# A change to a kernel

A Trainium2 kernel in raw Bass. Each change is traced through the code before it is run; then its result is given, and at the end why.

## The inputs

From the reference program:

~~~python
D_MODEL = 1024
BATCH = 1
SEQ = 512
DEPTH = 1
GRID_W = 64
CTX_LEN = 256
NORM_EPS = 1e-6
N_MOD = 6
MLA_HEADS = 8
MLA_NOPE = 64
MLA_ROPE = 32
MLA_V = 64
MLA_Q_LORA = 256
MLA_KV_LORA = 128
ROPE_BASE = 10000.0
Q_BLOCK = 128
S5_WIDTH = 512
S5_GROUP = 16
S5_GROUPS = S5_WIDTH // S5_GROUP
S5_STATE = 64
S5_DT_MIN = 0.001
S5_DT_MAX = 0.1
HY_WIDTH = 512
HY_ORDER = 2
HY_BANDS = 16
HY_POS_DIM = 1 + 2 * HY_BANDS
HY_FILTER_HIDDEN = 64
HY_FILTER_OUT = HY_ORDER * 2 * HY_WIDTH
HY_DECAY_TARGET = 1e-2
HY_DECAY_SHORT = 0.3
HY_DECAY_LONG = 1.5
HY_DECAY_SHIFT = 0.05
N_BRANCH = 3
D_FF = -(-8 * D_MODEL // (3 * 256)) * 256
OFF_CQ = 0
OFF_CKV = OFF_CQ + MLA_Q_LORA
OFF_KR = OFF_CKV + MLA_KV_LORA
OFF_S5 = OFF_KR + MLA_ROPE
OFF_HY = OFF_S5 + S5_WIDTH
OFF_GATE = OFF_HY + 3 * HY_WIDTH
IN_WIDTH = OFF_GATE + N_BRANCH * D_MODEL
kernel_name = "hybrid_mla_s5_hyena_prefix_dit"
~~~

The reference program's inputs, by name, type and shape:

~~~text
x: float32 [1, 512, 1024]
c: float32 [1, 1024]
ctx: float32 [1, 256, 1024]
c_ctx: float32 [1024]
ada_w: float32 [1, 1024, 6144]
ada_b: float32 [1, 6144]
norm_mix: float32 [1, 1024]
w_in: float32 [1, 1024, 5536]
mla_q_norm: float32 [1, 256]
mla_w_uq: float32 [1, 256, 768]
mla_kv_norm: float32 [1, 128]
mla_w_ukv: float32 [1, 128, 1024]
s5_lam_re: float32 [1, 2, 32, 64]
s5_lam_im: float32 [1, 2, 32, 64]
s5_log_dt: float32 [1, 2, 32]
s5_b_re: float32 [1, 2, 32, 64, 16]
s5_b_im: float32 [1, 2, 32, 64, 16]
s5_c_re: float32 [1, 2, 32, 16, 64]
s5_c_im: float32 [1, 2, 32, 16, 64]
s5_d: float32 [1, 512]
s5_w_glu: float32 [1, 512, 512]
hy_conv_w: float32 [1, 3, 1536]
hy_conv_b: float32 [1, 1536]
hy_f_w1: float32 [1, 33, 64]
hy_f_b1: float32 [1, 64]
hy_f_w2: float32 [1, 64, 64]
hy_f_b2: float32 [1, 64]
hy_f_w3: float32 [1, 64, 2048]
hy_f_freq: float32 [1, 64]
hy_bias: float32 [1, 2, 512]
w_branch_mla: float32 [1, 512, 1024]
w_branch_s5: float32 [1, 512, 1024]
w_branch_hy: float32 [1, 512, 1024]
w_out: float32 [1, 1024, 1024]
norm_ffn: float32 [1, 1024]
ffn_w_gu: float32 [1, 1024, 5632]
ffn_w_down: float32 [1, 2816, 1024]
final_norm: float32 [1024]
~~~

## The kernel

This version passes the check below. Parts that the changes do not touch are left out, as marked.

~~~python
from contextlib import ExitStack
import concourse.bass as bass
from concourse import mybir
F32 = mybir.dt.float32
F32R = mybir.dt.float32r
ACT = mybir.ActivationFunctionType
ALU = mybir.AluOpType
AX = mybir.AxisListType
P = 128
D = 1024
KD = D // P
T = 512
TT = T // P
TC = 256
# ... lines 15 to 21 left out
SCALE = float(QK) ** -0.5
G, GC, ST = 32, 16, 64
PAIRS = G // 2
L = 8
NCX, NCC = T // L, TC // L
NCH = NCX + NCC
W5 = 512
HC = 256
# ... lines 30 to 39 left out
C_ID, C_EYE16, C_GS, C_ALT, C_E9, C_K = 0, 128, 144, 148, 276, 285
C_N = C_K + NCH
# ... lines 42 to 52 left out
def build(nc, a, scratch, out):
    base = (nc.sbuf_base + 31) // 32 * 32
    ctx = ExitStack()
    with ctx:
        def sem(name):
            return ctx.enter_context(nc.semaphore(name))
# ... lines 59 to 71 left out
        def bank(b, n=512, o=0):
            return PS[:, 512 * b + o:512 * b + o + n]
        K = 1024
        r = Region(0, 14 * K)
        cst = r("cst", [P, C_N])
        ident = cst[:, C_ID:C_ID + P]
# ... lines 78 to 85 left out
        rs = r("rs", [P, 3, 6, 16])
        altr = r("altr", [P, P], F32R)
# ... lines 88 to 93 stand in the diff
        whi = [r(f"whi{i}", [P, 1024], F32R) for i in range(RING)]
        wlo = [r(f"wlo{i}", [P, 1024], F32R) for i in range(RING)]
        r = Region(62 * K, 94 * K)
        h_hi = r("h_hi", [P, KD, T], F32R)
        h_lo = r("h_lo", [P, KD, T], F32R)
# ... lines 99 to 105 stand in the diff
        U = r("U", [P, G, P])
        r = Region(Z + 81 * K, Z + 97 * K)
# ... lines 108 to 116 left out
        xt = r("xt", [P, TT + TTC, D])
        ada = [r(f"ada{i}", [P, KD, P]) for i in range(3)]
        sq0 = r("sq0", [P, D])
        r = Region(a_at, Z + 81 * K)
        us = r("us", [P, KT, W5])
        uch = r("uch", [NCH, L, W5])
        uch2 = r("uch2", [NCH, G, L, GC])
# ... lines 124 to 240 left out
        x2t = r("x2t", [P, TT, D])
# ... lines 242 to 247 left out
        bank_free = [sem(f"bank_free{b}") for b in range(8)]
# ... lines 249 to 251 left out
        s_phase = sem("phase")
        s_act, s_dve, s_dvx = sem("act_chain"), sem("dve_chain"), sem("dve_for_others")
        ld = {n: sem("in_" + n) for n in ("small", "x", "ctx", "rope", "uch", "kfilt", "kread", "s5", "ytok",
                                          "hyp", "w3", "win", "hyb", "x2", "fnorm", "out")}
        mm = {n: sem("pe_" + n) for n in ("vec", "ada", "xT", "s5in", "uT", "proj", "nT", "q", "att", "merge",
                                          "s5", "glu", "hy", "out", "norm", "up", "down", "end")}
        s = {n: sem("s_" + n) for n in (
            "silu", "vc", "s5a", "sq", "var", "sqrt", "xh", "htmp", "hth", "htl", "mod", "us", "zn", "ntmp", "nth", "ntl",
            "qrope", "krope", "av", "rc", "diag", "oatt", "aqk", "exp", "max", "pTh", "oun", "oth", "otl", "sig", "s5row", "s5col",
# ... lines 261 to 267 stand in the diff
        def wcols(w, k0, kt, c0, n):
            return w[k0 * P:(k0 + kt) * P, c0:c0 + n].rearrange("(k p) n -> p k n", p=P)
# ... lines 270 to 280 left out
        def merge_chunks(j):
            for m in range(KD):
                add(wcols(a["w_in"], 0, KD, O_GATE + j * D + m * P, P), KD, P)
# ... lines 284 to 295 left out
        for src, hi_, lo_ in ((a["dft_cos"], fc_hi, fc_lo), (a["dft_sin"], fs_hi, fs_lo)):
            for i in range(2):
                add(wcols(src, 2 * i, 2, 0, T), 2, T, "const",
# ... lines 299 to 319 left out
        ends = {}
        taken = {}
        counts = {}
        def close(ins, which, name):
            counts[which] = counts.get(which, 0) + 1
            ins.then_inc(mm[which], 1)
            ends[name] = (mm[which], counts[which])
        def wait(eng, at):
            eng.wait_ge(at[0], at[1])
        block = ctx.enter_context(nc.Block())
        @block.tensor
        def _(pe):
            nxt = [0]
            def open_(b, name):
                if uses[b]:
                    pe.wait_ge(bank_free[b], uses[b])
                uses[b] += 1
                taken[name] = (bank_free[b], uses[b])
# ... lines 338 to 359 left out
            def phase_end(k):
                pe.drain().then_inc(s_phase, 1)
                pe.wait_ge(s_phase, 3 * k)
            pe.wait_ge(ld["small"], 16 * NSMALL)
# ... lines 364 to 424 left out
            for i in range(4):
# ... lines 426 to 434 left out
                        close(ins, "proj", ("z", t))
# ... lines 436 to 451 stand in the diff
                for t in range(TT):
                    ins = pe.transpose(bank(k, P, t * P), ztok[:, t, k * P:(k + 1) * P], ident)
                close(ins, "nT", ("nT", k))
            for k in range(2):
                open_(2 + k, ("nT", 2 + k))
# ... lines 457 to 462 stand in the diff
            for t in range(TT):
                for hf in range(2):
                    b = 4 + (2 * t + hf) % 4
                    open_(b, ("q", t, hf))
                    for k, w in enumerate((w0, w1)):
                        q = qnT_hi[:, k, t * P:(t + 1) * P], qnT_lo[:, k, t * P:(t + 1) * P]
# ... lines 469 to 476 stand in the diff
                    ins = pe.transpose(bank(part, P, (t - t0) * P)[0:ROPE], krtok[:, t, :], ident)
# ... lines 478 to 541 left out
            def hyena_setup(step):
                if step in (1, 4):
                    if step == 1:
                        pe.wait_ge(ld["hyp"], 16 * NHYP)
# ... lines 546 to 550 left out
            def s5_setup(step):
                if step == 0:
                    pe.wait_ge(ld["s5"], 16 * NS5)
# ... lines 554 to 560 left out
                elif step == 2:
                    pe.wait_ge(s["s5row"], 1)
                    open_(0, "s5row")
                    for i in range(4):
                        ins = pe.transpose(bank(0, NPD, i * NPD), row[:, 8 + i, :], cst[0:NPD, C_ID:C_ID + NPD])
                    close(ins, "s5", "s5row")
            def merge(j, x, ready, between=None):
                for m in range(KD):
# ... lines 569 to 583 left out
                    close(ins, "merge", ("branch", j, m))
                    ends[("chunk", c)] = ends[("branch", j, m)]
# ... lines 586 to 592 stand in the diff
                pe.wait_ge(s["Hs"], 2 * (q + 1))
                b = 1 + half
                open_(b, ("Y", q, half))
                for j in range(4):
                    gl, g2 = 2 * j + half, half
                    o = PS[0:NCX, 512 * b + P * j:512 * b + P * (j + 1)]
                    sl = slice(64 * g2, 64 * g2 + 64)
                    pe.matmul(o, U[:, 8 * q + gl, NCC:NCC + NCX], Mt[:, gl, :], start=True, stop=False)
# ... lines 601 to 606 left out
            for q in range(4):
# ... lines 608 to 628 left out
                for part in range(2):
                    for d in range(2):
# ... lines 631 to 633 left out
                        for j in range(4):
                            for g2 in range(2):
                                o = PS[64 * g2:64 * g2 + 64, 512 * b + NCH * j:512 * b + NCH * (j + 1)]
                                c0 = 0 if d == 0 else NCC
                                ins = pe.matmul(o, WT[:, part, 4 * d + j, 64 * g2:64 * g2 + 64],
                                                U[:, 8 * q + 2 * j + g2, c0:c0 + NCH], start=True, stop=True)
# ... lines 640 to 645 left out
                ada_turned(5 + 2 * q, 0, False)
                taken["ada1"] = taken[("adaT", 4)]
# ... lines 648 to 665 stand in the diff
                ends[("chunk", c)] = ends[("glu", m)]
            merge(1, (o_hi, o_lo), HEADS + 4, hyena_setup)
            pe.wait_ge(s["alt"], 2)
            def taps(it, t):
                if t == 0:
                    pe.wait_ge(s["hid"], 2)
                    pe.wait_ge(ld["w3"], 16 * (it + 1))
# ... lines 673 to 682 left out
            for n in range(12):
                if n == 8:
                    for _ in range(4):
                        cc, _w = chunk()
                        assert chunks[cc][3] == "const"
# ... lines 688 to 719 left out
            for it, (half, o) in enumerate(CONVS):
# ... lines 721 to 760 left out
                else:
                    for i in range(2):
                        b = 6 + i
                        open_(b, ("c", it, i))
                        cs, cs2 = slice(i * P, (i + 1) * P), slice(HC + i * P, HC + (i + 1) * P)
# ... lines 766 to 774 left out
            pe.wait_ge(ld["x2"], 16)
# ... lines 776 to 814 left out
            pe.wait_ge(s["atl"], FT)
# ... lines 816 to 830 left out
            assert nxt[0] == len(chunks)
        @block.scalar
        def _(act):
            chain = [0]
            settled = [True]
            def after():
                if not settled[0]:
                    act.drain()
                settled[0] = False
                return act
            at = [0]
            def link(ins):
                chain[0] += 1
                ins.then_inc(s_act, 1)
                act.wait_ge(s_act, chain[0])
                settled[0] = True
            def split_to(c1):
                while at[0] <= min(c1, len(chunks) - 1):
                    c = at[0]
                    at[0] += 1
                    _, kt, n, kind, dest = chunks[c]
# ... lines 852 to 857 left out
                    else:
                        o = whi[i][:, 0:kt * n]
                        if c >= RING and chunks[c - RING][3] != "const":
                            wait(act, ends[("chunk", c - RING)])
                    after().activation(o, raw[i][:, 0:kt * n], ACT.Copy).then_inc(s_hi, 1)
            def phase_end(k):
                act.drain().then_inc(s_phase, 1)
# ... lines 865 to 870 stand in the diff
            act.wait_ge(ld["ctx"], 16)
            for t in range(KT):
                link(after().activation(sq0[:, :], xt[:, t, :], ACT.Square, accum_out=rs[:, 0, 0, t:t + 1]))
            act.drain().then_inc(s["sq"], 1)
            act.wait_ge(s["var"], 1)
            after().activation(rs[:, 0, 2, 0:KT], rs[:, 0, 1, 0:KT], ACT.Sqrt).then_inc(s["sqrt"], 1)
            def ada_rows(g, b):
# ... lines 878 to 880 left out
                copy(tmp[g % 2][0:2, :], bank(b)[0:2]).then_inc(bank_free[b], 1)
# ... lines 882 to 884 left out
            for j in range(2 * KD):
# ... lines 886 to 888 left out
                copy(o, tmp[j % 2][:, 0:TC if x else T]).then_inc(s["hth"], 1)
            split_to(22)
            for t in range(KT):
                wait(act, ends[("us", t)])
                copy(us[:, t, :], bank(t)).then_inc(bank_free[t], 1)
            act.wait_ge(ld["uch"], 16 * KT)
            copy(uch2[:, :, :, :], uch[:, :, :].rearrange("c s (g m) -> c g s m", g=G)).then_inc(s["us"], 1)
            split_to(23)
            for t in range(KT):
                wait(act, ends[("z", t)])
                if t < TT:
                    link(after().activation(sq1[:, :], bank(t, QL), ACT.Square, accum_out=rs[:, 1, 0, t:t + 1]))
# ... lines 901 to 929 stand in the diff
                copy(kT_hi[NOPE:QK, k0:k0 + n], bank(part, n)[0:ROPE]).then_inc(s["aqk"], 1)
            def head_in(h):
                wait(act, ends[("qT", h)])
                copy(qT_hi[:, :], bank(0)[0:QK]).then_inc(s["aqk"], 1)
                for part, (k0, n) in enumerate(((0, T), (T, TC))):
                    wait(act, ends[("k", h, part)])
                    copy(kT_hi[0:NOPE, k0:k0 + n], bank(1 + part, n)[0:NOPE]).then_inc(s["aqk"], 1)
            def weighted(h):
                rows = slice(64 * (h % 2), 64 * (h % 2) + 64)
                act.wait_ge(s["oatt"], h + 1)
                copy(o_hi[rows, h // 2, :], tmp[2][rows, :]).then_inc(s["oth"], 1)
            head_in(0)
            for h in range(HEADS):
                for t in range(TT):
                    i = TT * h + t
                    act.wait_ge(s["max"], i + 1)
                    after().activation(prob[:, t, :], bank(4 + 2 * (t % 2), KEYS), ACT.Exp, bias=mx[:, 2 * i + 1:2 * i + 2],
                                       scale=SCALE, accum_out=den[:, 0, h, t:t + 1])\
# ... lines 948 to 953 left out
                for t in range(TT):
                    ins = after().activation(tmp[0][:, t * P:(t + 1) * P], ident, ACT.Copy, scale=den[:, 1, h, t:t + 1])
                ins.then_inc(s["diag"], 1)
                for kt in range(KT):
                    wait(act, ends[("pT", h, kt)])
                    o = pTa_hi[:, kt, :] if kt < 4 else pTb_hi[:, kt - 4, :]
                    copy(o, bank((4, 6, 0)[kt % 3])).then_inc(s["pTh"], 1)
# ... lines 961 to 963 left out
                copy(tmp[1][:, :], bank(1)).then_inc(bank_free[1], 1)
# ... lines 965 to 970 left out
            def s5_setup(step):
                if step == 0:
                    act.wait_ge(ld["s5"], 16 * NS5)
                    after().activation(dt2[:, :], dt2[:, :], ACT.Exp).then_inc(s["s5c"], 1)
                elif step == 1:
                    for part, dst in enumerate((ctr, cti)):
                        for hf in range(2):
                            b = 4 + 2 * part + hf
                            wait(act, ends[("ct", part, hf)])
                            src = bank(b)[0:ST].rearrange("p (a g n) -> p a g n", g=2, n=GC)
                            for g2 in range(2):
                                ins = after().activation(dst[64 * g2:64 * g2 + 64, 16 * hf:16 * hf + 16, :],
                                                         src[:, :, g2, :], ACT.Copy, scale=1.0 - 2.0 * part)
# ... lines 984 to 998 left out
            def merged_hi(m):
                act.wait_ge(s["mg"], m + 1)
                copy(m_hi[:, m, :], merged[:, m, :]).then_inc(s["mh"], 1)
            def merge(j, c0, between=None):
                for m in range(KD):
# ... lines 1004 to 1007 left out
                    after().activation(tmp[m % 2][:, :], bank(2 * (m % 4)), ACT.Sigmoid).then_inc(bank_free[2 * (m % 4)], 1)
# ... lines 1009 to 1015 stand in the diff
                    act.wait_ge(s["Hs"], 2 * (q - 1))
                after().activation(tsin2[q % 2][:, :, :], ang_s[:, :, :], ACT.Sin)
                after().activation(tcos2[q % 2][:, :, :], ang_c[:, :, :], ACT.Sin).then_inc(s["trig"], 1)
            def s5_out(q, half):
                wait(act, ends[("Y", q, half)])
                if half == 0 and q:
                    act.wait_ge(ld["ytok"], 16 * TT * q)
                src = bank(1 + half)[0:NCX].rearrange("c (g t n) -> c g t n", g=4, t=L)
                o = Y2[:, :, :].rearrange("c t (g two n) -> c two g t n", g=4, two=2)[:, half]
                for g in range(4):
                    ins = copy(o[:, g], src[:, g])
                ins.then_inc(bank_free[1 + half], 1)
                wait(act, taken[("Y", q, half)])
                if half == 1:
                    for t in range(TT):
                        act.dma_start(y5tok[:, t, q * P:(q + 1) * P], Y2[16 * t:16 * t + 16, :, :])\
                            .then_inc(ld["ytok"], 16)
            trig(0)
            for q in range(4):
                for part in range(2):
                    for d in range(2):
                        b = 4 + 2 * part + d
                        wait(act, ends[("WT", q, part, d)])
                        copy(WT[:, part, 4 * d:4 * d + 4, :].rearrange("p a n -> p (a n)"), bank(b))\
# ... lines 1040 to 1046 left out
                act.dma_start(scratch[q], K2[:, :, :].rearrange("p l n -> p (l n)")).then_inc(ld["kfilt"], 16)
                act.wait_ge(ld["kfilt"], 16 * (q + 1))
                for st in range(L):
                    act.dma_start(Mt[GC * st:GC * (st + 1), :, :],
                                  scratch[q].rearrange("(g m) c -> m g c", m=GC)[:, :, (7 - st) * GC:(15 - st) * GC])\
                        .then_inc(ld["kread"], 16)
# ... lines 1053 to 1056 left out
            for k in range(4):
# ... lines 1058 to 1060 left out
                copy(yg_hi[:, k, :], yg[:, k, :]).then_inc(s["gth"], 1)
            split_to(78)
            for m in range(4):
# ... lines 1064 to 1066 left out
                copy(o_hi[:, m, :], yg[:, m, :]).then_inc(s["oth"], 1)
# ... lines 1068 to 1070 left out
            def taps_hi(it, t):
                n = TT * it + t
                act.wait_ge(s["hs"], n + 1)
                copy(ybuf[it][0][:, t, :], tmp[t % 2][:, :]).then_inc(s["hsh"], 1)
# ... lines 1075 to 1080 left out
            def tokens_out(n):
                wait(act, ends[("ht", n)])
                part, half, i = n // 4, n % 4 // 2, n % 2
                src = bank(6 + n % 2).rearrange("p (t c) -> p t c", t=TT)
                cs = slice(i * P, (i + 1) * P)
                if part == 0:
                    copy(u_hi[half][:, :, cs], src).then_inc(s["zt"], 1)
                else:
                    copy(g1t[half][:, :, cs], src).then_inc(bank_free[6 + n % 2], 1)
# ... lines 1090 to 1104 left out
            for it, (half, o) in enumerate(CONVS):
# ... lines 1106 to 1113 left out
                for j in range(4):
                    act.wait_ge(s["yt"], 4 * it + j + 1)
                    copy(y_hi[:, j, :], tmp[j % 2][:, :]).then_inc(s["yth"], 1)
# ... lines 1117 to 1119 left out
                if o == 0:
                    for t in range(TT):
                        act.wait_ge(s["ut"], TT * half + t + 1)
                        copy(u_hi[half][:, t, :], tmp[t % 2][:, 0:HC]).then_inc(s["uth"], 1)
                else:
                    for i in range(2):
                        act.wait_ge(s["oun"], 4 + 2 * half + i + 1)
                        copy(e_hi[:, 2 * half + i, :], tmp[i][:, :]).then_inc(s["oth"], 1)
            merge(2, 111, lambda m: m and merged_hi(m - 1))
            merged_hi(KD - 1)
            for k in range(KD):
                wait(act, ends[("x2T", k)])
                act.wait_ge(s["ml"], k + 1)
                copy(xT[:, k, :], bank(4 + k % 4)).then_inc(bank_free[4 + k % 4], 1)
            for m in range(KD):
                split_to(127 + m + 2)
                wait(act, taken[("wo", m)])
# ... lines 1137 to 1147 stand in the diff
                if f >= 3:
                    act.wait_ge(s["atl"], f - 2)
                elif f == 0:
                    act.wait_ge(s["h2l"], KD)
# ... lines 1152 to 1171 stand in the diff
            settled = [True]
            def after():
                if not settled[0]:
                    dve.drain()
                settled[0] = False
                return dve
            at = [0]
            def link(ins):
                chain[0] += 1
                ins.then_inc(s_dve, 1)
                dve.wait_ge(s_dve, chain[0])
                settled[0] = True
            def tt(o, x, y, op):
                return after().tensor_tensor(o, x, y, op)
            def low(o, x, hi_):
                return after().tensor_tensor(o, x, hi_.bitcast(F32), ALU.subtract)
            def split_to(c1):
                while at[0] <= min(c1, len(chunks) - 1):
                    c = at[0]
                    at[0] += 1
                    _, kt, n, kind, dest = chunks[c]
# ... lines 1193 to 1198 left out
            def phase_end(k):
                dve.drain().then_inc(s_phase, 1)
                dve.wait_ge(s_phase, 3 * k)
            def refine(v, sq, r_, t_, o):
                link(after().reciprocal(r_, sq))
# ... lines 1204 to 1217 left out
            dve.wait_ge(s["sq"], 1)
            link(after().tensor_scalar(rs[:, 0, 1, 0:KT], rs[:, 0, 0, 0:KT], 1.0 / D, EPS, ALU.mult, ALU.add))
            dve.drain().then_inc(s["var"], 1)
            dve.wait_ge(s["sqrt"], 1)
            refine(rs[:, 0, 1, 0:KT], rs[:, 0, 2, 0:KT], rs[:, 0, 3, 0:KT], rs[:, 0, 4, 0:KT], rs[:, 0, 5, 0:KT])
            for t in range(KT):
                after().tensor_scalar(xt[:, t, :], xt[:, t, :], rs[:, 0, 5, t:t + 1], None, ALU.mult).then_inc(s["xh"], 1)
# ... lines 1225 to 1241 left out
            for j in range(2 * KD):
# ... lines 1243 to 1249 left out
                dve.drain().then_inc(s["htmp"], 1)
# ... lines 1251 to 1254 left out
            for t in range(KT):
                dve.wait_ge(s["sq"], t + 2)
                o = 0 if t < TT else 256
                after().tensor_copy(ztok[:, t, o:416], bank(t, 416 - o, o)).then_inc(bank_free[t], 1)
            link(after().tensor_scalar(rs[:, 1, 1, 0:TT], rs[:, 1, 0, 0:TT], 1.0 / QL, EPS, ALU.mult, ALU.add))
            link(after().tensor_scalar(rs[:, 1, 1, TT:10], rs[:, 1, 0, TT:10], 1.0 / KVL, EPS, ALU.mult, ALU.add))
            dve.drain().then_inc(s["var"], 1)
            dve.wait_ge(s["sqrt"], 2)
            refine(rs[:, 1, 1, 0:10], rs[:, 1, 2, 0:10], rs[:, 1, 3, 0:10], rs[:, 1, 4, 0:10], rs[:, 1, 5, 0:10])
            for t in range(KT):
                wait(dve, taken[("z", t)])
                if t < TT:
# ... lines 1267 to 1273 stand in the diff
                o, hi_ = ((qnT_lo[:, 0, :], qnT_hi[:, 0, :]), (qnT_lo[:, 1, :], qnT_hi[:, 1, :]),
                          (kvT_lo[:, 0:T], kvT_hi[:, 0:T]), (kvT_lo[:, T:KEYS], kvT_hi[:, T:KEYS]))[i]
                low(o, tmp[i % 2][:, 0:TC if i == 3 else T], hi_).then_inc(s["ntl"], 1)
            for i in range(4):
# ... lines 1278 to 1283 left out
                dve.drain().then_inc(s["ntmp"], 1)
# ... lines 1285 to 1295 left out
            dve.wait_ge(ld["rope"], 16)
# ... lines 1297 to 1302 left out
            shape4 = [P, TT, HEADS, 16]
# ... lines 1304 to 1310 stand in the diff
                dve.wait_ge(s["aqk"], part + 1)
# ... lines 1312 to 1320 left out
            def weighted(h):
                rows = slice(64 * (h % 2), 64 * (h % 2) + 64)
# ... lines 1323 to 1326 left out
                dve.drain().then_inc(s["oatt"], 1)
            def weighted_low(h):
                rows = slice(64 * (h % 2), 64 * (h % 2) + 64)
# ... lines 1330 to 1332 left out
            for h in range(HEADS):
                for t in range(TT):
                    i = TT * h + t
                    wait(dve, ends[("s", h, t)])
                    link(after().tensor_reduce(mx[:, 2 * i:2 * i + 1], bank(4 + 2 * (t % 2), KEYS), AX.X, ALU.max))
# ... lines 1338 to 1360 left out
            def angles(q):
# ... lines 1362 to 1373 left out
                dve.drain().then_inc(s["angle"], 1)
            def s5_setup(step):
# ... lines 1376 to 1382 left out
                if step == 0:
                    dve.wait_ge(ld["s5"], 16 * NS5)
# ... lines 1385 to 1391 left out
                    dve.drain().then_inc(s["s5a"], 1)
# ... lines 1393 to 1396 left out
                elif step == 1:
# ... lines 1398 to 1409 left out
                    dve.drain().then_inc(s["s5row"], 1)
                elif step == 2:
# ... lines 1412 to 1420 left out
                    dve.drain().then_inc(s["s5a"], 1)
                elif step == 4:
# ... lines 1423 to 1437 left out
                    dve.drain().then_inc(s["s5r"], 1)
                elif step == 6:
                    angles(0)
            def hyena_setup(step):
                if step == 1:
                    dve.wait_ge(ld["hyp"], 16 * NHYP)
                    after().tensor_copy(altr[:, :], cst[:, C_ALT:C_ALT + P]).then_inc(s["alt"], 1)
                    after().tensor_copy(alt_row[:, :], hrnd[0:1, :]).then_inc(s["alt"], 1)
                    dve.wait_ge(s["alt"], 2)
                elif step in (2, 5):
# ... lines 1448 to 1453 left out
                    dve.drain().then_inc(s["hya"], 1)
            def merge(j, c0, between=None):
                for m in range(KD):
# ... lines 1457 to 1464 left out
                        wait(dve, taken[("branch", j, m)])
                        link(tt(merged[:, m, :], merged[:, m, :], tmp[2][:, :], ALU.add))
# ... lines 1467 to 1473 stand in the diff
                    gl = slice(16 * d + 4 * q, 16 * d + 4 * q + 4)
                    ds = slice(4 * d, 4 * d + 4)
                    sl = slice(7, None, -1) if d == 0 else slice(0, 8)
                    sh = [P, 4, 8, GC]
                    pr = lpr[:, gl, sl].unsqueeze(3).to_broadcast(sh)
                    pi = lpi[:, gl, sl].unsqueeze(3).to_broadcast(sh)
                    br = bbr[:, gl, :].unsqueeze(2).to_broadcast(sh)
                    bi = bbi[:, gl, :].unsqueeze(2).to_broadcast(sh)
# ... lines 1482 to 1489 left out
                    dve.drain().then_inc(s["pm"], 1)
# ... lines 1491 to 1493 left out
                if q:
                    dve.wait_ge(ld["kfilt"], 16 * q)
# ... lines 1496 to 1498 left out
                link(after().scalar_tensor_tensor(K2[:, 7, :], cst[:, C_EYE16:C_EYE16 + GC], vc1[:, dcol:dcol + 1],
# ... lines 1500 to 1503 left out
                for d in range(2):
                    gl0 = 16 * d + 4 * q
                    ds = slice(4 * d, 4 * d + 4)
# ... lines 1507 to 1552 left out
            for k in range(4):
                dve.wait_ge(s["gth"], k + 1)
                low(yg_lo[:, k, :], yg[:, k, :], yg_hi[:, k, :]).then_inc(s["gtl"], 1)
# ... lines 1556 to 1562 left out
            def taps_out(it, t):
# ... lines 1564 to 1566 left out
                dve.wait_ge(ld["win"], 16 * (n + 1))
# ... lines 1568 to 1572 left out
                if t == 0:
                    dve.wait_ge(ld["hyb"], 16 * (it + 1))
# ... lines 1575 to 1580 left out
            for n in range(12):
# ... lines 1582 to 1589 left out
                if 1 <= n <= 4:
                    v = n - 1
                    cs = slice(v % 2 * P, (v % 2 + 1) * P)
                    dve.wait_ge(s["zt"], n)
                    low(u_lo[v // 2][:, :, cs], bank(6 + v % 2).rearrange("p (t c) -> p t c", t=TT),
                        u_hi[v // 2][:, :, cs]).then_inc(bank_free[6 + v % 2], 1)
# ... lines 1596 to 1602 left out
            for it, (half, o) in enumerate(CONVS):
# ... lines 1604 to 1636 left out
                if o == 0:
# ... lines 1638 to 1640 left out
                    for t in range(TT):
# ... lines 1642 to 1645 left out
                        dve.drain().then_inc(s["ut"], 1)
# ... lines 1647 to 1649 left out
                else:
                    for i in range(2):
# ... lines 1652 to 1654 left out
                        dve.drain().then_inc(s["oun"], 1)
# ... lines 1656 to 1661 left out
            def merged_out(m):
                dve.drain().then_inc(s["mg"], 1)
# ... lines 1664 to 1675 left out
            after().tensor_scalar(vrow[:, :], bank(4), 1.0 / D, EPS, ALU.mult, ALU.add).then_inc(bank_free[4], 1)
            wait(dve, taken["ss"])
            dve.drain().then_inc(s["vf"], 1)
# ... lines 1679 to 1690 left out
            for f in range(FT):
                split_to(135 + 2 * f + 3)
                wait(dve, ends[("gu", f, 1)])
                wait(dve, taken[("gu", f, 0)])
                b = (2 * f + 1) % 8
# ... lines 1696 to 1715 stand in the diff
                pool.drain()
                return pool.tensor_tensor(o, x, y, op)
            def both(q, d, span):
                return slice(16 * d + 4 * q, 16 * d + 4 * q + 4), slice(4 * d, 4 * d + 4), [P, 4, span, GC]
            def output_matrices(q):
                clr, cli = clr2[q % 2], cli2[q % 2]
                for d in range(2):
                    gl, ds, sh = both(q, d, 9)
                    sl = slice(0, 9) if d == 0 else slice(None, None, -1)
                    pr = lpr[:, gl, sl].unsqueeze(3).to_broadcast(sh)
                    pi = lpi[:, gl, sl].unsqueeze(3).to_broadcast(sh)
                    cr = ctr[:, gl, :].unsqueeze(2).to_broadcast(sh)
                    ci = cti[:, gl, :].unsqueeze(2).to_broadcast(sh)
# ... lines 1729 to 1735 left out
                pool.drain().then_inc(s["cl"], 1)
            def side_by_side(q):
                for d in range(2):
                    gl, ds, _ = both(q, d, 8)
                    for dst, src in ((bdr, bbr), (bdi, bbi)):
                        pool.drain()
                        pool.tensor_copy(dst[0:64, ds, 0:GC], src[0:64, gl, :])
                        pool.tensor_copy(dst[64:P, ds, GC:2 * GC], src[64:P, gl, :])
            def input_matrices(q):
                for d in range(2):
                    gl, ds, sh = both(q, d, 8)
                    sl = slice(7, None, -1) if d == 0 else slice(0, 8)
                    pr = lpr[:, gl, sl].unsqueeze(3).to_broadcast(sh)
                    pi = lpi[:, gl, sl].unsqueeze(3).to_broadcast(sh)
                    br = bbr[:, gl, :].unsqueeze(2).to_broadcast(sh)
                    bi = bbi[:, gl, :].unsqueeze(2).to_broadcast(sh)
# ... lines 1752 to 1759 left out
                pool.drain().then_inc(s["pm"], 2)
            pool.wait_ge(s["s5r"], 1)
            pool.memset(bdr[:, :, :], 0.0)
# ... lines 1763 to 1769 stand in the diff
                for part in range(2):
                    for d in range(2):
# ... lines 1772 to 1777 left out
        def _(sp):
            at = [0]
            def load(o, i, which, n=16):
                sp.dma_start(o, i).then_inc(ld[which], 16)
            def ring_to(c1):
                while at[0] <= min(c1, len(chunks) - 1):
                    c = at[0]
                    at[0] += 1
                    src, kt, n, kind, dest = chunks[c]
                    i = c % RING
                    if c >= RING:
                        p = c - RING
                        if chunks[p][3] == "plain":
                            wait(sp, ends[("chunk", p)])
                        else:
                            sp.wait_ge(s_lo, nth_split[p] + 1)
                    sp.dma_start(raw[i][:, 0:kt * n].rearrange("p (k n) -> p k n", k=kt), src).then_inc(raw_in[i], 16)
            load(cst[:, :], a["cst"], "small")
            for name, rows in VECS:
                o = VOFF[name]
                src = a[name]
                load(vr1[o:o + rows, :], src.rearrange("(r p) -> r p", p=P), "small")
# ... lines 1800 to 1805 left out
            for t in range(KT):
                wait(sp, taken[("us", t)])
                load(uch[16 * t:16 * t + 16, :, :], us[:, t, :], "uch")
            wait(sp, ends[("us", KT - 1)])
            sp.wait_ge(s["htl"], 2 * KD)
            load(rope[:, :, :, :], a["rope"].rearrange("(t p) x f -> p t x f", p=P), "rope")
            ring_to(29)
            sp.wait_ge(s["otl"], HEADS)
# ... lines 1814 to 1820 left out
            ring_to(82)
            sp.wait_ge(s["otl"], HEADS + 4)
# ... lines 1823 to 1826 left out
            ring_to(98)
            for it, (half, o) in enumerate(CONVS):
                hs = slice(half * HC, (half + 1) * HC)
                if it:
                    wait(sp, ends[("f", it - 1, TT - 1)])
                    sp.wait_ge(s["hs"], TT * (it - 1) + 1)
                load(w3[:, :, :], a["hy_f_w3"].rearrange("h (o d c) -> h o d c", o=2, d=2)[:, o, :, hs], "w3")
                load(hyb[:, :], a["hy_bias"][o:o + 1, hs], "hyb")
                for t in range(TT):
                    n = TT * it + t
                    if n:
                        sp.wait_ge(s["hs"], n)
                    load(win[:, :, :], a["window"][t * P:(t + 1) * P].rearrange("p (o d c) -> p o d c", o=2, d=2)
                         [:, o, :, hs], "win")
                    if n == 0:
                        ring_to(110)
                if it == 0:
# ... lines 1844 to 1854 stand in the diff
    import math
    import numpy as np
    c = np.zeros((P, C_N), np.float64)
    c[:, C_ID:C_ID + P] = np.eye(P)
# ... lines 1859 to 1863 left out
    c[:, C_K:C_K + NCH] = np.arange(1, NCH + 1)
# ... lines 1865 to 1876 left out
    got = {"cst": c, "dft_cos": np.cos(ang), "dft_sin": -np.sin(ang), "zpos": zpos, "window": window,
# ... lines 1878 to 1909 left out
~~~

## The check

Each version is built for the chip and then run in the instruction-level simulator with its race detector on. The run must end, and the outputs must be finite and agree with the reference within bounds. A version can fail by a data race, a semaphore race, a deadlock, NaN or inf, wrong values, a read of memory that it has not written, or a refusal by the build. The simulator fills memory that was never written with NaN and refuses most reads of bytes that still belong to an earlier tile.

## Change 1, to the kernel above

~~~diff
--- before.py
+++ after.py
@@ -88,6 +88,7 @@
         alt_row = r("alt_row", [1, T], F32R)
         tmp = [r(f"tmp{i}", [P, T]) for i in range(3)]
         nyl = r("nyl", [1, HC], F32R)
+        junk = r("junk", [1, 8])
         RING = 4
         r = Region(14 * K, 62 * K)
         raw = [r(f"raw{i}", [P, 1024]) for i in range(RING)]
@@ -99,7 +100,8 @@
         r = Region(62 * K, 94 * K)
         ytok = r("ytok", [P, TT, D])
         fnorm = r("fnorm", [P, D])
-        fsq = r("fsq", [P, D])
+        fsq = r("fsq", [P, P])
+        fsum = r("fsum", [P, TT, KD])
         Z = 94 * K
         ZEND = 207 * K + 512
         r = Region(Z + 97 * K, ZEND)
@@ -261,7 +263,7 @@
             "s5c", "angle", "trig", "mag", "bb", "pm", "cl", "s5r", "K2", "WTd", "rot", "Hs", "Yq", "gelu", "gtmp", "gth", "gtl",
             "hya", "hys", "hid", "zc", "zt", "cv", "hs", "hsh", "hsl", "yt", "yth", "ytl", "ut", "uth", "utl",
             "alt", "mg", "gsc", "nyq", "mh", "ml", "x1", "sq2", "vf", "sf", "h2t", "h2h", "h2l", "silf", "at", "ath",
-            "atl", "x3", "yo", "fin")}
+            "atl", "x3", "yo", "fr", "fin_a", "fin")}
         chunks = []
         def add(src, kt, n, kind="split", dest=None):
             chunks.append((src, kt, n, kind, dest))
@@ -436,16 +438,17 @@
                 if i < 3:
                     close(ins, "proj", ("chunk", c))
             ends[("chunk", c)] = ends[("z", KT - 1)]
+            def chunks_turned(i0, i1):
+                for i in range(i0, i1):
+                    b = 6 + i % 2
+                    open_(b, ("uT", i))
+                    for j in range(4):
+                        g = 4 * i + j
+                        ins = pe.transpose(bank(b, NCH, j * NCH), uch2[:, g].rearrange("c s m -> c (s m)"),
+                                           cst[0:NCH, C_ID:C_ID + NCH])
+                    close(ins, "uT", ("uT", i))
             pe.wait_ge(s["us"], 1)
-            for i in range(8):
-                b = 6 + i % 2
-                open_(b, ("uT", i))
-                for j in range(4):
-                    g = 4 * i + j
-                    ins = pe.transpose(bank(b, NCH, j * NCH), uch2[:, g].rearrange("c s m -> c (s m)"),
-                                       cst[0:NCH, C_ID:C_ID + NCH])
-                close(ins, "uT", ("uT", i))
-            phase_end(1)
+            chunks_turned(0, 4)
             pe.wait_ge(s["zn"], KT)
             for k in range(2):
                 open_(k, ("nT", k))
@@ -457,6 +460,7 @@
                 for t in range(*((0, TT) if k == 0 else (TT, KT))):
                     ins = pe.transpose(bank(2 + k, P, (t % TT) * P), ztok[:, t, QL:QL + KVL], ident)
                 close(ins, "nT", ("nT", 2 + k))
+            chunks_turned(4, 6)
             pe.wait_ge(s["ntl"], 4)
             c0, w0 = chunk()
             c1, w1 = chunk()
@@ -469,8 +473,10 @@
                         ins = mm3(bank(b, 384), q, tuple(x[:, 0, hf * 384:(hf + 1) * 384] for x in w),
                                   k == 0, k == 1)
                     close(ins, "q", ("q", t, hf))
+                if t < 2:
+                    chunks_turned(6 + t, 7 + t)
             ends[("chunk", c0)] = ends[("chunk", c1)] = ends[("q", TT - 1, 1)]
-            phase_end(2)
+            phase_end(1)
             for part, (t0, t1) in enumerate(((0, TT), (TT, KT))):
                 open_(part, ("kr", part))
                 for t in range(t0, t1):
@@ -586,7 +592,7 @@
                     if between:
                         between(m)
             merge(0, (o_hi, o_lo), HEADS, s5_setup)
-            phase_end(3)
+            phase_end(2)
             def s5_out(q, half):
                 clr, cli = clr2[q % 2], cli2[q % 2]
                 pe.wait_ge(ld["kread"], 16 * L * (q + 1))
@@ -648,18 +654,19 @@
                 ends["ada1"] = ends[("adaT", 5 + 2 * q)]
             s5_out(3, 0)
             s5_out(3, 1)
-            pe.wait_ge(ld["ytok"], 16 * TT * 4)
             for k in range(4):
+                pe.wait_ge(ld["ytok"], 16 * TT * (k + 1))
                 open_(3 + k, ("yT", k))
                 for t in range(TT):
                     ins = pe.transpose(bank(3 + k, P, t * P), y5tok[:, t, k * P:(k + 1) * P], ident)
                 close(ins, "glu", ("yT", k))
-            pe.wait_ge(s["gtl"], 4)
             for m in range(4):
                 c, w = chunk()
                 b = 7 * (m % 2)
                 open_(b, ("glu", m))
                 for k in range(4):
+                    if m == 0:
+                        pe.wait_ge(s["gtl"], k + 1)
                     ins = mm3(bank(b), (w[0][:, k, :], w[1][:, k, :]), (yg_hi[:, k, :], yg_lo[:, k, :]),
                               k == 0, k == 3)
                 close(ins, "glu", ("glu", m))
@@ -865,6 +872,8 @@
                 act.wait_ge(s_phase, 3 * k)
             def copy(o, i):
                 return after().activation(o, i, ACT.Copy)
+            def warm(f):
+                after().activation(junk[0:1, 0:1], cst[0:1, 0:1], f)
             act.wait_ge(s["vc"], 1)
             after().activation(silc[:, :], vc1[:, 0:16], ACT.Silu).then_inc(s["silu"], 1)
             act.wait_ge(ld["x"], 16)
@@ -901,29 +910,34 @@
                 link(after().activation(sq1[:, 0:KVL], bank(t, KVL, QL), ACT.Square,
                                     accum_out=rs[:, 1, 0, TT + t:TT + t + 1]))
                 act.drain().then_inc(s["sq"], 1)
+            warm(ACT.Sqrt)
             act.wait_ge(s["var"], 2)
             after().activation(rs[:, 1, 2, 0:10], rs[:, 1, 1, 0:10], ACT.Sqrt).then_inc(s["sqrt"], 1)
-            for i in range(8):
-                b = 6 + i % 2
-                wait(act, ends[("uT", i)])
-                src = bank(b, 4 * NCH).rearrange("p (g c) -> p g c", g=4)
-                gs = slice(4 * i, 4 * i + 4)
-                copy(U[:, gs, NCC:NCC + NCX], src[:, :, 0:NCX])
-                copy(U[:, gs, 0:NCC], src[:, :, NCX:NCH])
-                copy(U[:, gs, NCC + NCX:P], src[:, :, NCX:NCH]).then_inc(bank_free[b], 1)
-            phase_end(1)
+            def chunks_turned(i0, i1):
+                for i in range(i0, i1):
+                    b = 6 + i % 2
+                    wait(act, ends[("uT", i)])
+                    src = bank(b, 4 * NCH).rearrange("p (g c) -> p g c", g=4)
+                    gs = slice(4 * i, 4 * i + 4)
+                    copy(U[:, gs, NCC:NCC + NCX], src[:, :, 0:NCX])
+                    copy(U[:, gs, 0:NCC], src[:, :, NCX:NCH])
+                    copy(U[:, gs, NCC + NCX:P], src[:, :, NCX:NCH]).then_inc(bank_free[b], 1)
+            chunks_turned(0, 4)
             split_to(26)
             for i in range(4):
                 act.wait_ge(s["ntmp"], i + 1)
                 o = (qnT_hi[:, 0, :], qnT_hi[:, 1, :], kvT_hi[:, 0:T], kvT_hi[:, T:KEYS])[i]
                 copy(o, tmp[i % 2][:, 0:TC if i == 3 else T]).then_inc(s["nth"], 1)
+            chunks_turned(4, 6)
             for t in range(TT):
                 for hf in range(2):
                     b = 4 + (2 * t + hf) % 4
                     wait(act, ends[("q", t, hf)])
                     copy(qtok[:, t, 4 * hf:4 * hf + 4, :].rearrange("p h d -> p (h d)"), bank(b, 384))\
                         .then_inc(bank_free[b], 1)
-            phase_end(2)
+                if t < 2:
+                    chunks_turned(6 + t, 7 + t)
+            phase_end(1)
             split_to(29)
             for part, (k0, n) in enumerate(((0, T), (T, TC))):
                 wait(act, ends[("kr", part)])
@@ -1009,7 +1023,7 @@
                     if between:
                         between(m)
             merge(0, 27, s5_setup)
-            phase_end(3)
+            phase_end(2)
             def trig(q):
                 act.wait_ge(s["angle"], q + 1)
                 if q >= 2:
@@ -1137,11 +1151,13 @@
                 if m >= 2:
                     wait(act, ends[("ssk", m - 2)])
                 after().activation(sqk[m % 2][:, :], xT[:, m, :], ACT.Square).then_inc(s["sq2"], 1)
+            warm(ACT.Sqrt)
             act.wait_ge(s["vf"], 1)
             after().activation(srow[:, :], vrow[:, :], ACT.Sqrt).then_inc(s["sf"], 1)
             for k in range(KD):
                 act.wait_ge(s["h2t"], k + 1)
                 copy(h_hi[:, k, :], tmp[k % 2][:, :]).then_inc(s["h2h"], 1)
+            warm(ACT.Silu)
             for f in range(FT):
                 split_to(135 + 2 * f + 3)
                 wait(act, ends[("gu", f, 0)])
@@ -1152,20 +1168,25 @@
                 after().activation(tmp[f % 3][:, :], bank((2 * f) % 8), ACT.Silu).then_inc(bank_free[(2 * f) % 8], 1)
                 wait(act, taken[("gu", f, 1)])
                 copy(act_hi[:, f, :], tmp[f % 3][:, :]).then_inc(s["ath"], 1)
+            def finished(m):
+                wait(act, ends[("yo", m)])
+                link(copy(ytok[:, :, m * P:(m + 1) * P], bank(4 + m % 4).rearrange("p (t c) -> p t c", t=TT)))
+                for t in range(TT):
+                    ins = after().activation(fsq[:, :], bank(4 + m % 4, P, t * P), ACT.Square,
+                                             accum_out=fsum[:, t, m:m + 1])
+                ins.then_inc(bank_free[4 + m % 4], 1)
             for m in range(KD):
                 split_to(179 + 4 * m + 6)
                 if m:
-                    wait(act, ends[("yo", m - 1)])
-                    copy(ytok[:, :, (m - 1) * P:m * P], bank(4 + (m - 1) % 4).rearrange("p (t c) -> p t c", t=TT))\
-                        .then_inc(bank_free[4 + (m - 1) % 4], 1)
-            wait(act, ends[("yo", KD - 1)])
-            copy(ytok[:, :, D - P:D], bank(7).rearrange("p (t c) -> p t c", t=TT)).then_inc(bank_free[7], 1)
-            wait(act, taken[("yo", KD - 1)])
-            for t in range(TT):
-                link(after().activation(fsq[:, :], ytok[:, t, :], ACT.Square, accum_out=rs[:, 2, 0, t:t + 1]))
-            act.drain().then_inc(s["sq"], 1)
+                    finished(m - 1)
+            finished(KD - 1)
+            warm(ACT.Sqrt)
             act.wait_ge(s["var"], 3)
             after().activation(rs[:, 2, 2, 0:TT], rs[:, 2, 1, 0:TT], ACT.Sqrt).then_inc(s["sqrt"], 1)
+            act.wait_ge(s["fr"], 1)
+            for t in (2, 3):
+                after().activation(ytok[:, t, :], ytok[:, t, :], ACT.Copy, scale=rs[:, 2, 5, t:t + 1])\
+                    .then_inc(s["fin_a"], 1)
         @block.vector
         def _(dve):
             chain = [0]
@@ -1267,7 +1288,6 @@
                     after().tensor_scalar(ztok[:, t, 0:QL], ztok[:, t, 0:QL], rs[:, 1, 5, t:t + 1], None, ALU.mult)
                 after().tensor_scalar(ztok[:, t, QL:QL + KVL], ztok[:, t, QL:QL + KVL],
                                   rs[:, 1, 5, TT + t:TT + t + 1], None, ALU.mult).then_inc(s["zn"], 1)
-            phase_end(1)
             split_to(26)
             def low_n(i):
                 dve.wait_ge(s["nth"], i + 1)
@@ -1304,7 +1324,7 @@
             rotate(qtok[:, :, :, NOPE:QK:2], qtok[:, :, :, NOPE + 1:QK:2],
                    rope[:, :, 0, :].unsqueeze(2).to_broadcast(shape4), rope[:, :, 1, :].unsqueeze(2).to_broadcast(shape4),
                    T, ("p (t h f) -> p t h f", {"t": TT, "h": HEADS}))
-            phase_end(2)
+            phase_end(1)
             split_to(29)
             link(after().memset(ones[:, :], 1.0))
             for part, (k0, n) in enumerate(((0, T), (T, TC))):
@@ -1467,7 +1487,7 @@
                     if between:
                         between(m)
             merge(0, 27, s5_setup)
-            phase_end(3)
+            phase_end(2)
             for q in range(4):
                 tsin, tcos = tsin2[q % 2], tcos2[q % 2]
                 for d in range(2 if q == 0 else 0):
@@ -1696,20 +1716,31 @@
                 tt(tmp[f % 3][:, :], bank(b), tmp[f % 3][:, :], ALU.mult).then_inc(bank_free[b], 1)
                 dve.wait_ge(s["ath"], f + 1)
                 low(act_lo[:, f, :], tmp[f % 3][:, :], act_hi[:, f, :]).then_inc(s["atl"], 1)
+            def weighted_out(m):
+                wait(dve, taken[("yo", m)])
+                if m == 0:
+                    dve.wait_ge(ld["fnorm"], 16)
+                cs = slice(m * P, (m + 1) * P)
+                tt(ytok[:, :, cs], ytok[:, :, cs], fnorm[:, cs].unsqueeze(1).to_broadcast([P, TT, P]), ALU.mult)
             for m in range(KD):
                 split_to(179 + 4 * m + 6)
                 wait(dve, ends[("down", m)])
                 after().scalar_tensor_tensor(xT[:, m, :], bank(m % 4), modx[:, 40 + m:41 + m], xT[:, m, :],
                                          ALU.mult, ALU.add).then_inc(bank_free[m % 4], 1)
-            dve.wait_ge(s["sq"], 8)
+                if m >= 2:
+                    weighted_out(m - 2)
+            weighted_out(KD - 2)
+            wait(dve, taken[("yo", KD - 1)])
+            link(after().tensor_reduce(rs[:, 2, 0, 0:TT], fsum[:, :, :], AX.X, ALU.add))
             link(after().tensor_scalar(rs[:, 2, 1, 0:TT], rs[:, 2, 0, 0:TT], 1.0 / D, EPS, ALU.mult, ALU.add))
             dve.drain().then_inc(s["var"], 1)
+            weighted_out(KD - 1)
             dve.wait_ge(s["sqrt"], 3)
             refine(rs[:, 2, 1, 0:TT], rs[:, 2, 2, 0:TT], rs[:, 2, 3, 0:TT], rs[:, 2, 4, 0:TT], rs[:, 2, 5, 0:TT])
-            dve.wait_ge(ld["fnorm"], 16)
-            for t in range(TT):
-                after().scalar_tensor_tensor(ytok[:, t, :], ytok[:, t, :], rs[:, 2, 5, t:t + 1], fnorm[:, :],
-                                         ALU.mult, ALU.mult).then_inc(s["fin"], 1)
+            dve.drain().then_inc(s["fr"], 1)
+            for t in (0, 1):
+                after().tensor_scalar(ytok[:, t, :], ytok[:, t, :], rs[:, 2, 5, t:t + 1], None, ALU.mult)\
+                    .then_inc(s["fin"], 1)
         @block.gpsimd
         def _(pool):
             def product(o, x, y, op=ALU.mult):
@@ -1763,7 +1794,7 @@
             pool.memset(bdi[:, :, :], 0.0)
             side_by_side(0)
             output_matrices(0)
-            pool.wait_ge(s_phase, 9)
+            pool.wait_ge(s_phase, 6)
             for q in range(1, 4):
                 wait(pool, ends[("K", q - 1)])
                 side_by_side(q)
@@ -1844,11 +1875,12 @@
                     ring_to(114)
             wait(sp, taken[("c", 3, 1)])
             load(x2t[:, :, :], a["x"].rearrange("(t p) d -> p t d", p=P), "x2")
-            ring_to(len(chunks) - 1)
+            ring_to(182)
             wait(sp, ends[("gu", FT - 1, 1)])
             load(fnorm[:, :], a["final_norm"].rearrange("(r n) -> r n", r=1).to_broadcast([P, D]), "fnorm")
-            for t in range(TT):
-                sp.wait_ge(s["fin"], t + 1)
+            ring_to(len(chunks) - 1)
+            for t in (0, 2, 1, 3):
+                sp.wait_ge(s["fin_a" if t >= 2 else "fin"], t % 2 + 1)
                 load(out[t * P:(t + 1) * P, :], ytok[:, t, :], "out")
             sp.wait_ge(ld["out"], 16 * TT)
 def _constants():
~~~

### Trace

1. Hunks in order.
- `junk` [1, 8], 32 bytes, in Region(0, 14K).
- `fsq` shrinks to [P, P]; `fsum` [P, 4, 8] is new; both in Region(62K, 94K).
- Semaphores `fr`, `fin_a` are added.
- PE: the uT transposes (banks 6, 7) become `chunks_turned`, run as 0-3, 4-5, 6, 7 around nT and q; old `phase_end(1)` goes, the others are renumbered 1 and 2.
- PE: the `ytok` wait is per k; the `gtl` wait is per k inside glu m=0 (bank 0).
- ACT: `warm`; uT evacuation into `U` is split the same way; phases renumbered.
- ACT tail: `finished(m)` copies and squares banks 4-7; scales `ytok` tiles 2, 3.
- DVE: phases renumbered; `weighted_out`, a reduce of `fsum`, scaling of tiles 0, 1.
- Pool: `s_phase` 9 becomes 6.
- SP: `ring_to(182)`, then `fnorm`, then the other chunks; output order 0, 2, 1, 3.

2. Phase counts. Each of PE, ACT and DVE performs `.then_inc(s_phase, 1)` for k=1 and k=2, then `wait_ge(s_phase, 3 * k)`. Three increments release 3, six release 6. No engine reaches its second increment before 3 is reached, so neither wait can be met by a later phase's increments. The Pool wait of 6 names the same program point as the old 9. Any `s_phase` wait in left-out lines cannot be checked.

3. Banks 6 and 7 on PE: uT 0(6), 1(7), 2(6), 3(7), nT on 0-3, uT 4(6), 5(7), q(0) on 4, 5, uT 6(6), q(1) on 6, 7, uT 7(7), q(2) on 4, 5, q(3) on 6, 7. ACT evacuates: uT 0-3, nth, uT 4-5, q(0), uT 6, q(1), uT 7, q(2), q(3). The per-bank orders are identical and each evacuation adds one `bank_free`. Every `open_` waits for the count of the preceding tenants. The three `U` copies carry the increment on the last one; `after()` drains before it, so the first two are complete.

4. Can this interleave deadlock? ACT waits `ntmp` before evacuating uT 4. `ntmp` needs nT, which PE issues before uT 4 and which needs `zn`. `zn` needs `sqrt` 2, given by ACT before uT 0. PE waits `ntl` 4 after issuing uT 4-5, and DVE makes `ntl` from `nth`, which ACT makes before evacuating uT 4. q(1,0) on bank 6 needs uT 6 freed, and ACT does that after q(0), already closed by PE. ACT's `split_to(26)` reaches the slot of chunk 22, at or before z, so it does not need a later uT. No cycle.

5. Does anything overwrite `uch2` before uT 7 now that the first barrier is gone? `U` starts Region(Z+97K, ZEND), 16 KiB of 16.5 KiB. `uch2` sits in Region(a_at, Z+81K) after 12 KiB of `us` and 16 KiB of `uch`. New concurrent writes include `qnT_*`, `kvT_*` and `qtok`. Their declarations and the value of `a_at` are left out. The printed lines show `ztok` written before the old barrier and `rope` loaded without waiting for it; the later kT and head buffers are written after the new phase 1, which PE reaches only after uT 7. A direct overlap of `qtok` or `qnT` with `uch2` cannot be shown, nor excluded; this stays a residual risk.

6. `tmp` without the barrier: the last h-stage users are ACT's `hth` copies and DVE's lows. DVE's own lows waited for the former and precede its `ntmp` writes. Uses of `tmp` by the uT work: none. Closed.

7. `ytok` DMA counts. Can 16·4·(k+1) be filled by a later batch, the hazard that the Trainium skill's DMA page gives for in-flight DMAs sharing a semaphore? ACT runs `if half == 0 and q: act.wait_ge(ld["ytok"], 16 * TT * q)` before issuing batch q. Batch 1 starts only with the value at 64, batch 3 only at 192. Thus 64, 128, 192 and 256 each mean whole batches landed. PE reads columns k·P only, disjoint from a batch in flight.

8. End of yT(0) no longer implies that batch 3 has left `Y2`. Would a gelu write touch `Y2`? `yg` and `Y2` placements are left out; ACT's own gelu loop follows its DMA issue. Nothing printed makes them overlap.

9. glu m=0: banks 3-6 hold yT, bank 0 holds glu. DVE adds `gtl` once per k after `gth` k+1, and `gth` k follows yT(k), all closed before `open_(0)`. ACT's `split_to(78)` comes after its four `gth`; PE may wait in `chunk()`, but ACT needs nothing from glu there. m=1-3 inherit the k=3 wait. Closed.

10. `warm`: reads `cst[0:1, 0:1]`, loaded before everything through the small loads and set to the identity's 1, so Sqrt and Silu stay finite. `junk` is written and never read, and successive writes have drains between. In, out and partition are legal for ScalarE. The visible part of Region 0 is 1524+1152+512+2048+6144+1024 = 12404 bytes of 14336; the rest is left out, and growth is 32 bytes.

11. SP tail. FT = 22, gate/up chunks 135-178, down chunks 179-210. `ring_to(182)` needs the low split of 178, done by DVE at f=20 (`135+40+3`=178). gu(21) uses 177 and 178 and splits up to 180, all loaded. Then `fnorm` over old `h_lo` follows gu's end; chunks 183 and up follow. ACT's `split_to(185)` at m=0 waits for those only, and SP waits for nothing from down before `fnorm`. Closed.

12. `finished(m)`: the copy to `ytok` is linked, so complete; four squares read [P,128] slices at t·128 of the same bank, matching `(t c)`. The last square frees the bank. Earlier ones precede it through drains, so `taken[("yo", m)]` orders both `ytok` columns and `fsum[:, 0:4, m]`. All 32 `fsum` columns are written for m=0..7 before DVE's reduce, which waits for yo 7. The reduce gives [P, 4].

13. DVE loop: at m=2 it waits for ACT's `finished(0)`, which ACT reaches at its m=1 after `split_to(189)`. That needs the end of chunk 185, third chunk of down(1), and DVE has already split up to 189 at m=1 and updated for down(1). At m=7, `weighted_out(5)` needs ACT's m=6 splits to 209, requiring chunk 205 in down(6), complete. No cycle. The PE order of yo within down is left out; its bank order is 4+m%4 as before.

14. Final arithmetic: squares come from PSUM, so weighting `ytok` early does not alter the variance. `var` reaches 3 once. The old eighth `sq` increment and its wait both vanish. `dve.drain().then_inc(s["fr"], 1)` follows `weighted_out(7)` and refine, so ACT's in-place scaling of tiles 2, 3 sees weights and `rs` slot 5, and DVE's tiles 0, 1 follow the same drain. SP waits fin 1, fin_a 1, fin 2, fin_a 2; each matches its tile. Values equal y·r·weight up to rounding. VectorE inputs share a start partition and ACT's [P,1] scale is a legal pointer operand.

15. Weighing: no printed line yields a fault. The riskiest new access is the DVE in-place write of `ytok` columns beside ACT, closed by `wait(dve, taken[("yo", m)])`. The unproved point is aliasing of left-out buffers in steps 5 and 8. The forecast is a pass.

Verdict before the run: it passes the check (chance of passing: 80 in 100).

### Result

The version passed the check.

## Why change 1 passed

A near version deadlocked:

~~~text
DeadlockException: Deadlock detected!
simulate(): machine quiescent with 35 timeline(s) still parked — deadlock:
  core 0 I-12617: parked on SemWait { wait: SyncWait { sync_type: semaphore, id: 132, ant_name: Some("in_fnorm"), wait_mode: sem_ge_imm, wait_value: Some(16), wait_reg: None }, receive_overhead_ns: 11 }
  core 0 I-13461: parked on SemWait { wait: SyncWait { sync_type: semaphore, id: 113, ant_name: Some("chunk_lo"), wait_mode: sem_ge_imm, wait_value: Some(147), wait_reg: None }, receive_overhead_ns: 0 }
[cut]
~~~

From that version to this one:

~~~diff
--- before.py
+++ after.py
@@ -1876,7 +1876,8 @@
             wait(sp, taken[("c", 3, 1)])
             load(x2t[:, :, :], a["x"].rearrange("(t p) d -> p t d", p=P), "x2")
-            ring_to(len(chunks) - 1)
+            ring_to(182)
             wait(sp, ends[("gu", FT - 1, 1)])
             load(fnorm[:, :], a["final_norm"].rearrange("(r n) -> r n", r=1).to_broadcast([P, D]), "fnorm")
+            ring_to(len(chunks) - 1)
             for t in (0, 2, 1, 3):
                 sp.wait_ge(s["fin_a" if t >= 2 else "fin"], t % 2 + 1)
~~~

The easiest place to break was the queue order on SP. DVE's `weighted_out(0)`, reached at m=2, runs `dve.wait_ge(ld["fnorm"], 16)`. Before that DVE has split only up to `split_to(179 + 4 * m + 6)`, which is chunk 193.

In the near version SP ran `ring_to(len(chunks) - 1)` first. To load chunk c >= RING, the ring waits for chunk c - 4, for split chunks through `sp.wait_ge(s_lo, nth_split[p] + 1)`. Loading chunk 198 therefore needs the low split of chunk 194, which DVE does only at m=3. The `fnorm` load sat behind that wait, so SP waited for DVE and DVE for SP. The message shows both waits: `in_fnorm` for 16 and `chunk_lo` for 147. That 147 is the count for chunk 194 is likely; `nth_split` is filled in left-out lines.

Here `ring_to(182)` needs only splits up to 178, which DVE makes at f=20. SP then waits for `ends[("gu", FT - 1, 1)]`, which needs no `fnorm`, and issues the load. Only then does `ring_to(len(chunks) - 1)` follow. When DVE reaches m=2 the load no longer depends on a later split. The rule comes from the code: SP issues in program order, and a wait there holds back every later load.

The trace in hindsight. The forecast was right. Step 11 decided it: it counted 178 for `ring_to(182)` and found that SP waits for nothing from down before `fnorm`. It never named the consumer, `dve.wait_ge(ld["fnorm"], 16)` at m=2, and step 13 ruled out a cycle there without that wait. Step 15 put the riskiest access at `ytok` instead. So the real risk was closed from the SP side only. Recounted, the numbers hold, but one clause of step 11 is too narrow. ACT's `split_to(185)` does not wait for the loads of chunks 183 and up only: for split chunks it also runs `wait(act, ends[("chunk", c - RING)])`, up to chunk 181 in down(0). That wait needs no `fnorm`, so the conclusion stands. Step 4 (where z stands among the chunks), steps 5 and 8 (buffer placement) and step 13 (the order of yo within down) rested on left-out lines. The pass shows no overlap or stall that the simulator caught there; it settles nothing about the chip.

To carry over. When a consumer's wait for a load moves earlier into a loop, check which ring waits stand before that load on the issuing queue, and whether any needs a split that the same consumer makes only after its wait.
